# A change to a kernel

A Trainium2 kernel in raw Bass. Each change is traced through the code before it is run; then its result is given, and at the end why.

## The inputs

From the reference program:

~~~python
D_MODEL = 1024
BATCH = 1
SEQ = 512
DEPTH = 1
CHUNK = 64
D_MLSTM = D_MODEL // 2
D_POOL = D_MODEL - D_MLSTM
N_HEADS = 4
HEAD_DIM = D_MLSTM // N_HEADS
CONV_WIDTH = 4
POOL_WINDOWS = (2, 4, 8, 16)
N_POOL_GROUPS = len(POOL_WINDOWS)
POOL_GROUP_DIM = D_POOL // N_POOL_GROUPS
N_EXPERT_GROUPS = 4
EXPERTS_PER_GROUP = 8
N_EXPERTS = N_EXPERT_GROUPS * EXPERTS_PER_GROUP
TOP_K = 2
D_EXPERT = D_MODEL // 2
MOE_BLOCK = 128
EPS = 1e-6
COL_U = 0
COL_V = COL_U + D_MLSTM
COL_O = COL_V + D_MLSTM
COL_I = COL_O + D_MLSTM
COL_F = COL_I + N_HEADS
COL_P = COL_F + N_HEADS
IN_COLS = COL_P + D_POOL
DEPTH_2 = 2
N_A = DEPTH_2 // 2
N_B = DEPTH_2 - N_A
CHUNK_2 = 128
D_GATE = D_MODEL
N_GROUPS = 8
GROUP_DIM = D_GATE // N_GROUPS
N_HEADS_2 = 8
HEAD_DIM_2 = 64
V_DIM = 2 * HEAD_DIM_2
QK_WIDTH = N_HEADS_2 * 2 * HEAD_DIM_2
V_WIDTH = N_HEADS_2 * V_DIM
Q_BLOCK = 128
D_FF = int(math.ceil(8 * D_MODEL / 3 / 256) * 256)
_drawn_inputs = setup_inputs
def setup_inputs(seed=0):
    out = dict(first_inputs(seed))
    for name, value in second_inputs(seed + 1).items():
        if name != "x":
            out[name + "_2"] = value
    return out
def setup_inputs(seed=0):
    import zlib
    import numpy as np
    out = dict(_drawn_inputs(seed))
    spreads = {}
    factors = {'b_igate': 200.0,
     'b_router_group': 3.08,
     'b_router_expert': 2.745,
     'b_norm_2': 3.422,
     'b_lambda_2': 5.873,
     'b_subln_2': 3.441}
    for name, (base, spread) in spreads.items():
        noise = np.random.default_rng([zlib.crc32(name.encode()), seed]).standard_normal(out[name].shape)
        drawn = base * np.exp(spread * noise) if base else spread * noise
        out[name] = jnp.asarray(drawn.astype(out[name].dtype))
    for name, factor in factors.items():
        out[name] = (out[name] * factor).astype(out[name].dtype)
    return out
~~~

## The kernel

This version passes the check below. Parts that the changes do not touch are left out, as marked.

~~~python
from contextlib import ExitStack
import collections
import math
import concourse.bass as bass
from concourse import mybir
F32 = mybir.dt.float32
F32R = mybir.dt.float32r
BF16 = mybir.dt.bfloat16
I32 = mybir.dt.int32
ALU = mybir.AluOpType
ACT = mybir.ActivationFunctionType
AX = mybir.AxisListType.X
P = 128
D = 1024
T = 512
TB = 4
KC = 8
NE = 32
DE = 512
CAP = 128
NOVF = 7
NBLK = NE + NOVF
# ... lines 23 to 39 left out
    def up(self):
        self.n += 1
        return self.sem, 1
    def now(self):
        return self.sem, self.n
class Ring:
    def __init__(self, S, banks):
        self.S, self.banks, self.groups, self.counts = S, banks, {}, {}
# ... lines 48 to 50 left out
    def plan(self, name, n, freed="bank_act", full="mm", on=None, start=0):
        for i in range(start, start + n):
            values = []
            for sem in (full, freed):
                self.counts[sem] = self.counts.get(sem, 0) + 1
                values += [sem, self.counts[sem]]
            turn = self.turn if on is None else on
            z = self.kept[name, i] if (name, i) in self.kept else turn.popleft()
            self.groups[name, i] = values + [z, self.last[z]]
            self.last[z] = (name, i)
            if (name, i) not in self.kept:
                turn.append(z)
    def back(self, name, i=0):
        self.turn.append(self.kept[name, i])
    def bank(self, name, i=0):
        return self.banks[self.groups[name, i][4]]
    def full(self, name, i=0):
        g = self.groups[name, i]
        return self.S(g[0]), g[1]
    def done(self, name, i=0):
        g = self.groups[name, i]
        return self.S(g[2]), g[3]
    def fill(self, name, i=0):
        return self.S(self.groups[name, i][0]), 1
    def free(self, name, i=0):
        return self.S(self.groups[name, i][2]), 1
    def claim(self, e, name, i=0):
        before = self.groups[name, i][5]
        if before is not None:
            e.wait_ge(*self.done(*before))
        return self.bank(name, i)
class Stream:
    def __init__(self, S):
        self.S, self.items, self.w, self.ends, self.index = S, [], [], {}, {}
# ... lines 85 to 99 left out
    def add(self, name, ap, a, b, gain=None):
# ... lines 101 to 131 left out
    def high(self, e, upto):
        while self.n_hi < min(upto, len(self.w)):
# ... lines 134 to 140 left out
            if gain is None:
                for c in (slice(0, n // 2), slice(n // 2, n)):
                    e.activation(hi[:, c], raw[:, c], ACT.Copy).then_inc(self.S("w_hi"), 1)
# ... lines 144 to 150 left out
    def low(self, e, upto):
        while self.n_lo < min(upto, len(self.w)):
# ... lines 153 to 156 left out
            for h, c in enumerate((slice(0, n // 2), slice(n // 2, n))):
                e.wait_ge(self.S("w_hi"), 2 * j + h + 1)
                if gain is None:
                    e.tensor_tensor(lo[:, c], raw[:, c], hi[:, c].bitcast(F32), ALU.subtract).then_inc(self.S("w_lo"), 1)
# ... lines 161 to 176 left out
def program(nc, g, out):
    ctx = ExitStack()
    with ctx:
        scope = [ctx]
        where = {}
        def sb(name, shape, dt=F32):
            t = scope[-1].enter_context(nc.sbuf_tensor(name, shape, dt))
            where[name] = nc.sbuf_base - math.prod(shape[1:]) * (2 if dt == BF16 else 4)
            return t
# ... lines 186 to 191 left out
        S = Sems(nc, ctx)
        R = Ring(S, [ctx.enter_context(nc.psum_tensor(f"ps{i}", [P, 512], F32)) for i in range(8)])
        W = Stream(S)
        def stt(e, o, x, s, y, o1, o2):
            return e.scalar_tensor_tensor(out=o, in0=x, scalar=s, in1=y, op0=o1, op1=o2)
        def mm(e, o, l, r, start, stop):
            return e.matmul(o, l, r, start=start, stop=stop, skip_group_check=True)
# ... lines 199 to 202 left out
        X = sb("X", [P, TB, D])
        XN = sb("XN", [P, TB, D])
# ... lines 205 to 209 left out
        small = sb("small", [P, 64])
# ... lines 211 to 215 left out
        DST = sb("DST", [P, NBLK], I32)
        CT = sb("CT", [1, 8], I32)
        TOK = sb("TOK", [P, NBLK], I32)
# ... lines 219 to 231 left out
        GA, S2 = sb("GA", [P, D]), sb("S2", [P, D])
        EG = sb("EG", [P, 2560])
        G2 = EG[:, 1280:1280 + D]
# ... lines 235 to 237 left out
        hT1 = [sb("hT1h", [P, KC, T], F32R), sb("hT1l", [P, KC, T], F32R)]
        UC = [XN[:, 0, 0:512], XN[:, 0, 512:1024], XN[:, 1, 0:512], XN[:, 1, 512:1024]]
        SO = [XN[:, 2, 0:512], XN[:, 2, 512:1024], XN[:, 3, 0:512], XN[:, 3, 512:1024]]
# ... lines 241 to 250 left out
        QK = [[sb(f"QK{z}{i}", [P, T]) for i in range(2)] for z in range(2)]
# ... lines 252 to 264 left out
        LG = sb("LG", [P, TB, 36])
        CI = sb("CI", [P, 275], I32)
        CJ = sb("CJ", [P, 275])
        ID = sb("ID", [P, 2, 8])
        ST_ = sb("SX", [P, 16, TB])
        W4 = sb("W4", [P, TB, 4])
# ... lines 271 to 274 left out
        AA = sb("AA", [P, TB, 32], BF16)
        ZS = sb("ZS", [P, 2, TB * 32])
        W64 = sb("W64", [P, 2, TB * 32])
        NO = sb("NO", [P, 5, 32])
        SF = sb("SF", [P, 3, 8], I32)
        IDI = sb("IDI", [P, 2, 8], I32)
# ... lines 281 to 287 stand in the diff
        pop()
        pop()
        W.raw.append(sb("raw3", [P, SLOT]))
        for i in range(2, 4):
            W.hi.append(sb(f"whi{i}", [P, SLOT], F32R))
# ... lines 293 to 308 left out
        UT = sb("UT", [P, KC, T])
        hT2 = [sb("hT2h", [P, KC, T], F32R), sb("hT2l", [P, KC, T], F32R)]
# ... lines 311 to 314 left out
        Y2 = [[XN[:, 2 * tb + k, :] for k in range(2)] for tb in range(2)]
# ... lines 316 to 319 left out
        hT3 = [sb("hT3h", [P, KC, T], F32R), sb("hT3l", [P, KC, T], F32R)]
        AT = [sb("ATh", [P, 8, T], F32R), sb("ATl", [P, 8, T], F32R)]
        pop()
        push()
        QO = sb("QO", [P, 8, T])
        KF = sb("KF", [P, 8, T])
        hT4 = [sb("hT4h", [P, KC, T], F32R), sb("hT4l", [P, KC, T], F32R)]
        O2 = sb("O2", [P, T])
# ... lines 328 to 330 left out
        hT5 = [sb("hT5h", [P, KC, T], F32R), sb("hT5l", [P, KC, T], F32R)]
        AT5 = [sb("AT5h", [P, 8, T], F32R), sb("AT5l", [P, 8, T], F32R)]
# ... lines 333 to 414 left out
        A_, V_ = "bank_act", "bank_vec"
# ... lines 416 to 435 left out
        R.plan("tf0", 1, V_, on=six, start=6)
        R.plan("tf0", 1, V_, on=seven, start=7)
# ... lines 438 to 459 left out
        R.plan("ada3", 2, XA, "mm_x", misc)
# ... lines 461 to 466 left out
        R.plan("ada4", 2, XV, "mm_x", sums)
        R.turn.remove(2)
        R.turn.remove(3)
        R.plan("wo0", TB, V_, on=four)
        W.ends[W.index["wo"][1]] = R.full("wo0", 3)
        for name in ("wo1.0", "rb", "wo1.1", "tx0", "wo1.2", "tx1", "lg0", "lg1", "wo1.3", "tx2", "tx3", "lg2", "lg3"):
            if name[:2] == "tx":
                R.plan(f"{name}.0", 1, A_)
                R.plan(f"{name}.1", 1, V_)
            else:
                R.plan(name, 1, V_)
        for i in range(2):
# ... lines 479 to 484 stand in the diff
        for n in range(NE):
            if n > 0:
                R.plan(f"et{n - 1}", 1, V_)
            R.plan(f"eg{n}", 1, A_)
            W.mid(W.index[f"eg{n}"][0])
# ... lines 490 to 494 left out
            if n + 1 < NE:
                R.plan(f"x{n + 1}", 2, V_)
            R.plan(f"eu{n}", 1, V_)
            W.mid(W.index[f"eu{n}"][0])
            W.ends[W.index[f"eu{n}"][1]] = R.full(f"eu{n}")
        R.plan(f"et{NE - 1}", 1, V_)
# ... lines 501 to 503 left out
        R.plan("jn", 2 * TB, V_)
        R.plan("tf1", 8, V_)
# ... lines 506 to 509 left out
        for name, gi in GORDER:
            R.plan(f"{name}.{gi // 2}.{gi % 2}", 1, A_ if name == "gu" else V_)
        for i in range(4):
            W.ends[W.index["gu"][i]] = R.full(f"gu.{i}.1")
        for h in range(2):
            n_plan(f"go{h}", "go", W.index["go"][2 * h:2 * h + 2], V_)
        def ffn_plan(l):
            R.plan(f"tf{2 if l == 0 else 4}", 8, V_)
            ng = nd = 0
            for f0, fn in FG:
                for f in range(0, fn, 2):
                    R.plan(f"fg{l}.{ng}", 2, A_)
                    W.ends[W.index[f"fg{l}"][ng]] = R.full(f"fg{l}.{ng}", 1)
                    R.plan(f"fu{l}.{ng}", 2, V_)
                    W.ends[W.index[f"fu{l}"][ng]] = R.full(f"fu{l}.{ng}", 1)
                    ng += 1
                for h in range(2):
                    js = W.index[f"fd{l}"][nd:nd + 2]
                    if nd < 10:
                        n_plan(f"fd{l}.{f0}.{h}", "fd", js, V_)
# ... lines 530 to 576 left out
        R.turn = collections.deque(sorted(R.turn, key=lambda z: (z == late, z in turned or z in sums)))
# ... lines 578 to 594 left out
        def rms_act(e, c, tb):
            e.activation(XN[:, tb, :], X[:, tb, :], ACT.Square, scale=D ** -0.5, accum_out=small[:, tb:tb + 1]).then_inc(
# ... lines 597 to 605 left out
        def normalize_vec(e, c, *tbs):
            for tb in tbs or range(TB):
                e.wait_ge(S("rstd"), 4 * c + tb + 1)
                e.tensor_scalar(XN[:, tb, :], X[:, tb, :], small[:, 8 + tb:9 + tb], None, ALU.mult).then_inc(S("xn"), 1)
        norm_of = [0, None, 4, 5, 6]
        def features_pe(e, c, lo=0, hi=KC):
            for kc in range(lo, hi):
                b = R.claim(e, f"tf{c}", kc)
                for tb in range(TB):
                    if kc == 0:
                        e.wait_ge(S("xn"), 4 * norm_of[c] + tb + 1)
# ... lines 617 to 623 left out
        def late_features_pe(e, c):
# ... lines 625 to 632 left out
            def rows(tb):
                return S("xn"), SECOND[tb] if c == 1 else 4 * norm_of[c] + tb + 1
            for tb in range(3):
                e.wait_ge(*rows(tb))
# ... lines 637 to 649 left out
        def features_act(e, c, hT, gain):
            for kc in range(KC):
                e.wait_ge(*R.full(f"tf{c}", kc))
                scale = 1.0 if gain is None else gain(kc)
# ... lines 654 to 811 left out
        def ada5_pe(e, *halves):
            for i in halves:
                c, h = i // 2, i % 2
                if h == 0:
                    e.wait_ge(S(f"early{c}"), 32)
                if c == 0:
                    R.claim(e, "ada5", h)
                m = mm(e, R.bank("ada5", h)[:, :], sc[:, c:c + 1].broadcast_to([P, P]), PART5[c][:, h * 512:(h + 1) * 512], c == 0, c == 7)
                if c == 7:
                    m.then_inc(*R.fill("ada5", h))
# ... lines 822 to 875 left out
        def pool_pe(e, gi):
            b = R.claim(e, "pw", gi)
            e.wait_ge(S("pool_in"), gi + 1)
            mm(e, b[:, :], WQ[:, 2, gi, :], CY[gi % 2], True, True).then_inc(*R.fill("pw", gi))
# ... lines 880 to 898 left out
        def first_pe(e):
# ... lines 900 to 911 left out
            e.wait_ge(S("c_pool"), 1)
# ... lines 913 to 942 left out
            e.wait_ge(S("c_pool"), 3)
# ... lines 944 to 977 left out
            def columns(j, k):
# ... lines 979 to 981 left out
                for c in (2 * k, 2 * k + 1):
                    at = c if j == 4 else 8 + c
                    i = mm(e, b[:, at:at + 1], acc[j % 2][:, c * P:(c + 1) * P], onesf[:, 0:1], True, True)
# ... lines 985 to 992 left out
            def bias(kc):
                i = mm(e, rb[:, 0:36], onesf[:, :], WSH[:, kc, :], kc == 0, kc == KC - 1)
# ... lines 995 to 997 left out
            turn_x1_pe(e, 0)
            rows_wo_pe(e, 2)
            turn_x1_pe(e, 1)
            rows_wo_pe(e, 3, lambda kc: logits_pe(e, kc // 4, (2 * kc % 8, 2 * kc % 8 + 1)))
            turn_x1_pe(e, 2)
# ... lines 1003 to 1011 stand in the diff
            for tb in range(TB):
                for s in range(tb + 1):
                    mm(e, b[:, tb * 32:(tb + 1) * 32], tri[:, :] if s == tb else oneb[:, :], AA[:, s, :], s == 0, s == tb)
# ... lines 1015 to 1029 stand in the diff
            for q, j in enumerate(W.index["wo"][2:4]):
                w = W.parts(j)
                for k in range(4):
                    kc = 4 * (1 - q) + k
                    if tb == 0 and k % 2 == 0:
                        e.wait_ge(*W.half(j, k // 2))
# ... lines 1036 to 1040 left out
        def turn_x1_pe(e, tb):
            e.wait_ge(S("x1"), 4 + tb + 1)
            for half in range(2):
                b = R.claim(e, f"tx{tb}.{half}")
                for k in range(4):
                    kc = 4 * half + k
                    i = e.transpose(b[:, k * P:(k + 1) * P], X[:, tb, kc * P:(kc + 1) * P], ident[:, :])
                i.then_inc(*R.fill(f"tx{tb}.{half}"))
        def logits_pe(e, tb, kcs=range(KC)):
# ... lines 1050 to 1053 left out
            for kc in kcs:
                if kc % 4 == 0:
                    e.wait_ge(*R.done(f"tx{tb}.{kc // 4}"))
                i = mm(e, R.bank(f"lg{tb}")[:, 0:36], XF[tb % 2][:, kc, :], WG[:, kc, :], kc == 0, kc == KC - 1)
            if kcs[-1] == KC - 1:
                i.then_inc(*R.fill(f"lg{tb}"))
        def first_act(e, own):
            e.dma_start(CR[:, :], g["c"].rearrange("a (r p) -> (a r) p", p=P)).then_inc(S("cr"), 16)
            for tb in range(TB):
                e.dma_start(X[:, tb, :], g["x"][0, tb * P:(tb + 1) * P, :]).then_inc(S(f"x_in{tb}"), 16)
            e.wait_ge(S("c_vec"), 2)
            e.activation(small[:, 60:61], epst[:, 0:1], ACT.Silu).then_inc(*own.up())
# ... lines 1066 to 1078 left out
            for j in range(2):
                e.activation(WIh[0][:, :, 32 * j:32 * j + 4], WIF[:, :, 4 * j:4 * j + 4], ACT.Copy).then_inc(S("wif_hi"), 1)
# ... lines 1081 to 1092 left out
            def query(h):
# ... lines 1094 to 1096 left out
                e.activation(QK[h % 2][0][:, :], R.bank(f"mq{h}")[:, :], ACT.Copy, scale=float(P) ** -0.5).then_inc(*R.free(f"mq{h}"))
# ... lines 1098 to 1108 left out
            def skip(h):
                e.wait_ge(*R.full(f"mk{h}"))
                e.activation(UC[h], UC[h], ACT.Copy, scale=col("sk", h)).then_inc(S("uc_skip"), 1)
# ... lines 1112 to 1124 left out
            e.activation(RW[2], RW[2], ACT.Exp, scale=-1.0).then_inc(*own.up())
# ... lines 1126 to 1135 left out
            e.activation(E2[:, :, :], RMC[:, 16:32].rearrange("p (a c) -> p a c", a=TB), ACT.Exp, scale=2.0).then_inc(S("e2"), 1)
# ... lines 1137 to 1139 left out
            e.dma_start(y_d.rearrange("(p a) (b n) -> p (a b) n", p=P, n=256),
                        ZR[:, :].unsqueeze(1).broadcast_to([P, 32, 256])).then_inc(S("y_zero"), 16)
# ... lines 1142 to 1167 left out
            for tb in range(TB):
                e.wait_ge(*R.full("v", tb))
                e.activation(VN[:, tb, :, 0:P], R.bank("v", tb)[:, :].rearrange("p (a c) -> p a c", a=4), ACT.Copy).then_inc(
                    *R.free("v", tb))
            for gi in range(4):
                e.wait_ge(*R.done("pw", gi))
                e.activation(hT1[0][:, 4 + gi, :], PT[:, gi, 16:528], ACT.Copy).then_inc(S("mix_hi"), 1)
            W.high(e, W.index["wo"][1] + 1)
            def squares(h):
                for i in range(2):
                    e.wait_ge(*R.full(f"su{h}", i))
                    for k in range(2):
                        tb = 2 * i + k
                        e.activation(QK[h // 2][h % 2][:, tb * P:(tb + 1) * P], R.bank(f"su{h}", i)[:, k * (P + 1):k * (P + 1) + P],
                                     ACT.Square, scale=P ** -0.5, accum_out=HS[:, h, 0, tb:tb + 1]).then_inc(S("h_sq"), 1)
            def mix_high(h):
                e.wait_ge(S("hh"), h + 1)
                e.activation(hT1[0][:, h, :], UC[h], ACT.Copy).then_inc(S("mix_hi"), 1)
            squares(0)
            squares(1)
            e.dma_start(G2, g["norm2_g"].partition_broadcast(P).rearrange("p a d -> p (a d)")).then_inc(S("g2"), 16)
# ... lines 1189 to 1196 left out
            e.activation(small[:, 60:61], epst[:, 0:1], ACT.Exp).then_inc(*own.up())
            def turned(tb):
# ... lines 1199 to 1201 left out
                e.activation(XF[tb % 2][:, 0:4, :], R.bank(f"tx{tb}.0")[:, :].rearrange("p (c n) -> p c n", c=4),
                             ACT.Copy).then_inc(*R.free(f"tx{tb}.0"))
# ... lines 1204 to 1206 left out
            mean_square(0)
            turned(0)
            mean_square(1)
            turned(1)
            mean_square(2)
# ... lines 1212 to 1221 stand in the diff
            e.memset(epst[:, 0:1], EPS).then_inc(S("c_vec"), 1)
            e.memset(epst[:, 1:2], -0.5).then_inc(S("c_vec"), 1)
            e.memset(oneb[:, :], 1.0).then_inc(S("c_vec"), 1)
            for a in AR:
                e.memset(a[:, :].bitcast(F32), 0.0).then_inc(S("c_vec"), 1)
# ... lines 1227 to 1237 left out
            stt(e, modc[:, 8:16], R.bank("ada1")[:, 0:8], 1.0, VT[:, vec["n1"]:vec["n1"] + 8], ALU.add, ALU.mult).then_inc(
# ... lines 1239 to 1245 left out
            for j in range(2):
                s = slice(32 * j, 32 * j + 4)
                e.wait_ge(S("wif_hi"), j + 1)
                e.tensor_tensor(WIh[1][:, :, s], WIF[:, :, 4 * j:4 * j + 4], WIh[0][:, :, s].bitcast(F32),
                                ALU.subtract).then_inc(S("wif_lo"), 1)
            def conv(cb):
# ... lines 1252 to 1256 left out
                for t in range(3):
                    e.wait_ge(*own.now())
                    i = stt(e, cy[:, 3 - t:512], UC[cb][:, 0:509 + t], col("cw", 4 * t + cb), cy[:, 3 - t:512], ALU.mult, ALU.add)
# ... lines 1260 to 1268 left out
            def masked(h):
                e.wait_ge(*R.full(f"mM{h}"))
                if h == 0:
                    e.wait_ge(S("c_pool"), 2)
                else:
                    e.wait_ge(S("ee"), h)
                e.tensor_tensor(tmpT[0][:, :].rearrange("p (a c) -> p a c", a=4),
                                R.bank(f"mM{h}")[:, :].rearrange("p (a c) -> p a c", a=4),
                                neg[:, :].unsqueeze(1).broadcast_to([P, 4, P]), ALU.add).then_inc(S("dg"), 1)
# ... lines 1278 to 1283 left out
            def pooled(gi):
# ... lines 1285 to 1294 left out
                e.tensor_tensor(pw, pw, PT[:, gi, 16:528], ALU.subtract).then_inc(S("pool_in"), 1)
# ... lines 1296 to 1312 left out
            e.wait_ge(S("c_pool"), 5)
# ... lines 1314 to 1318 left out
            stt(e, RW[1], RW[1], 0.0, RW[2], ALU.min, ALU.subtract).then_inc(*own.up())
# ... lines 1320 to 1324 left out
            e.tensor_tensor(RW[0], RW[0], RW[3], ALU.subtract).then_inc(S("gate_r"), 1)
# ... lines 1326 to 1328 left out
            stt(e, RW[3], RW[3], -1.0, RW[2], ALU.mult, ALU.subtract).then_inc(S("gate_m"), 1)
# ... lines 1330 to 1370 left out
            def mix_low(c, x, k):
                e.wait_ge(S("mix_hi"), k)
                e.tensor_tensor(hT1[1][:, c, :], x, hT1[0][:, c, :].bitcast(F32), ALU.subtract).then_inc(S("mix_lo"), 1)
            def scaled(h):
                ms, dd, x, rs = (HS[:, h, k, :] for k in range(4))
                for i in range(2):
                    den = R.bank(f"su{h}", i)[:, 0:258].rearrange("p (a c) -> p a c", a=2)[:, :, P:P + 1]
                    e.wait_ge(S("h_sq"), 4 * h + 2 * i + 2)
                    e.tensor_copy(x[:, 2 * i:2 * i + 2].unsqueeze(2), den).then_inc(*own.up())
# ... lines 1380 to 1386 left out
                stt(e, x, dd, EPS, ms, ALU.mult, ALU.add).then_inc(S("h_var"), 1)
# ... lines 1388 to 1390 left out
                for i in range(2):
                    num = R.bank(f"su{h}", i)[:, 0:258].rearrange("p (a c) -> p a c", a=2)[:, :, 0:P]
                    e.tensor_tensor(tmpT[h % 2][:, 2 * P * i:2 * P * (i + 1)].rearrange("p (a c) -> p a c", a=2), num,
                                    rs[:, 2 * i:2 * i + 2].unsqueeze(2).broadcast_to([P, 2, P]), ALU.mult).then_inc(*R.free(f"su{h}", i))
            def finish(h):
                e.wait_ge(*R.full(f"bk{h}"))
                e.wait_ge(S("uc_skip"), h + 1)
                stt(e, UC[h], R.bank(f"bk{h}")[:, :], col("mn", h), UC[h], ALU.mult, ALU.add).then_inc(*R.free(f"bk{h}"))
# ... lines 1399 to 1417 left out
            def joined(name, i, n, hs):
# ... lines 1419 to 1424 left out
                e.tensor_tensor(X[:, n % 4, hs], X[:, n % 4, hs], t, ALU.add).then_inc(S("x1"), 1)
# ... lines 1426 to 1431 left out
            def rows(tb):
                e.wait_ge(S("rstd"), 4 + tb + 1)
                stt(e, XN[:, tb, :], X[:, tb, :], small[:, 8 + tb:9 + tb], G2[:, :], ALU.mult, ALU.mult).then_inc(*own.up())
                e.wait_ge(*own.now())
                e.tensor_tensor(XN[:, tb, :], XN[:, tb, :], S2[:, :], ALU.add).then_inc(S("xn"), 1)
            def logit(tb):
# ... lines 1438 to 1440 left out
                stt(e, LG[:, tb, :], R.bank(f"lg{tb}")[:, 0:36], small[:, 8 + tb:9 + tb], RB[:, :], ALU.mult, ALU.add).then_inc(
# ... lines 1442 to 1447 left out
            stt(e, GC[:, 0:8], b[:, 0:8], 1.0, VT[:, vec["n2"]:vec["n2"] + 8], ALU.add, ALU.mult).then_inc(*own.up())
# ... lines 1449 to 1454 left out
            for i, w in ((1, WSH), (0, WG)):
                e.tensor_tensor(w[:, :, :], WR[:, :, :], GC[:, 8 * i:8 * i + 8].unsqueeze(2).broadcast_to([P, KC, 36]), ALU.mult).then_inc(
# ... lines 1457 to 1459 left out
            for k in range(2):
                ks = slice(k * 512, (k + 1) * 512)
                e.wait_ge(*R.full("ada4", k))
                e.wait_ge(S("g2"), 16)
                stt(e, G2[:, ks], R.bank("ada4", k)[:, :], 1.0, G2[:, ks], ALU.add, ALU.mult).then_inc(*R.free("ada4", k))
            e.wait_ge(S("c_pool"), 12)
            e.tensor_copy(CJ[:, :], CI[:, :]).then_inc(*own.up())
            e.tensor_scalar(IDI[:, 1, :], CI[:, 267:275], 31, None, ALU.bitwise_and).then_inc(*own.up())
            e.tensor_scalar(IDI[:, 0, :], CI[:, 267:275], 2047 - 31, None, ALU.bitwise_and).then_inc(*own.up())
            e.wait_ge(*own.now())
            e.tensor_copy(ID[:, :, :], IDI[:, :, :]).then_inc(*own.up())
# ... lines 1471 to 1475 left out
            rows(0)
            joined("wo1.2", 0, 6, hs)
            turned(1)
            rows(1)
            logit(0)
            logit(1)
            rows(2)
            joined("wo1.3", 0, 7, hs)
# ... lines 1484 to 1490 stand in the diff
            def bc(x, n):
                return x.unsqueeze(2).broadcast_to([P, TB, n])
            def bt(x, n):
                return x.unsqueeze(1).broadcast_to([P, TB, n])
            def sx(i):
                return ST_[:, i, :]
            EJ, EB = CJ[:, 36:68], CJ[:, 68:100]
            gl = LG[:, :, 0:4]
            e.memset(NO[:, 4, :], 0.0).then_inc(*own.up())
            e.wait_ge(*R.done("lg3"))
            e.tensor_reduce(sx(0), gl, AX, ALU.max).then_inc(*own.up())
            e.wait_ge(*own.now())
            e.tensor_tensor(W4[:, :, :], gl, bc(sx(0), 4), ALU.is_equal).then_inc(*own.up())
            e.wait_ge(*own.now())
            e.tensor_tensor(W4[:, :, :], W4[:, :, :], bt(CJ[:, 0:4], 4), ALU.mult).then_inc(*own.up())
            e.wait_ge(*own.now())
            e.tensor_reduce(sx(1), W4[:, :, :], AX, ALU.max).then_inc(*own.up())
            e.wait_ge(*own.now())
            e.tensor_tensor(OG[:, :, :], W4[:, :, :], bc(sx(1), 4), ALU.not_equal).then_inc(*own.up())
            e.wait_ge(*own.now())
            for tb in range(TB):
                stt(e, LE[:, tb, :].rearrange("p (a c) -> p a c", a=4), OG[:, tb, :].unsqueeze(2).broadcast_to([P, 4, 8]), -BIG,
                    LG[:, tb, 4:36].rearrange("p (a c) -> p a c", a=4), ALU.mult, ALU.add).then_inc(*own.up())
            e.wait_ge(*own.now())
            for k in range(2):
                e.tensor_reduce(sx(4 + k), LE[:, :, :], AX, ALU.max).then_inc(*own.up())
                e.wait_ge(*own.now())
                e.tensor_tensor(W32[:, :, :], LE[:, :, :], bc(sx(4 + k), 32), ALU.is_equal).then_inc(*own.up())
                e.wait_ge(*own.now())
                e.tensor_tensor(W32[:, :, :], W32[:, :, :], bt(CJ[:, 4:36], 32), ALU.mult).then_inc(*own.up())
                e.wait_ge(*own.now())
                e.tensor_reduce(sx(6), W32[:, :, :], AX, ALU.max).then_inc(*own.up())
                e.wait_ge(*own.now())
                e.tensor_tensor(OH[:, k, :, :], W32[:, :, :], bc(sx(6), 32), ALU.is_equal).then_inc(*own.up())
                e.wait_ge(*own.now())
                if k == 0:
# ... lines 1527 to 1535 stand in the diff
            e.wait_ge(*R.full("rk"))
            CN = R.bank("rk")[:, 128:160]
# ... lines 1538 to 1544 stand in the diff
            e.wait_ge(*own.now())
            e.tensor_tensor_scan(NO[:, 1, :], NO[:, 0, :], NO[:, 4, :], 0.0, ALU.add, ALU.add).then_inc(*own.up())
            e.wait_ge(*own.now())
            e.tensor_tensor(NO[:, 2, :], NO[:, 1, :], NO[:, 0, :], ALU.subtract).then_inc(*own.up())
            e.wait_ge(*own.now())
            e.tensor_scalar(NO[:, 3, :], NO[:, 2, :], float(CAP), float((NE - 1) * CAP), ALU.mult, ALU.add).then_inc(*own.up())
            e.wait_ge(*own.now())
            e.tensor_tensor(NO[:, 3, :], NO[:, 3, :], EB, ALU.subtract).then_inc(*own.up())
            e.wait_ge(*own.now())
            stt(e, ZZ[1], RKp, float(CAP), bt(NO[:, 3, :], 32), ALU.is_ge, ALU.mult).then_inc(*R.free("rk"))
# ... lines 1555 to 1557 left out
            e.tensor_tensor(W64[:, :, :], OH[:, :, :, :].rearrange("p k t n -> p k (t n)"),
                            ZS[:, 0, :].unsqueeze(1).broadcast_to([P, 2, TB * 32]), ALU.mult).then_inc(*own.up())
            e.wait_ge(*own.now())
            SLT, SROW, SBLK = (SF[:, i, :] for i in range(3))
            e.tensor_reduce(SLT, W64[:, :, :].rearrange("p k (t n) -> p (k t) n", t=TB), AX, ALU.max).then_inc(*own.up())
            e.wait_ge(*own.now())
# ... lines 1564 to 1581 stand in the diff
            e.wait_ge(*own.now())
# ... lines 1583 to 1599 stand in the diff
            e.tensor_tensor(IE[:, :, :], NO[0:1, 1, :].unsqueeze(1).broadcast_to([1, NOVF, 32]), n_of, ALU.is_gt).then_inc(*own.up())
            e.tensor_tensor(IF_[:, :, :], NO[0:1, 2, :].unsqueeze(1).broadcast_to([1, NOVF, 32]), n_of, ALU.is_le).then_inc(*own.up())
            e.tensor_scalar(CV[:, 7:8], NO[0:1, 1, 31:32], -1.0, float(NOVF), ALU.mult, ALU.add).then_inc(*own.up())
            e.wait_ge(*own.now())
            e.tensor_tensor(IE[:, :, :], IE[:, :, :], IF_[:, :, :], ALU.mult).then_inc(*own.up())
            e.wait_ge(*own.now())
            e.tensor_tensor(IE[:, :, :], IE[:, :, :], EJ[0:1, :].unsqueeze(1).broadcast_to([1, NOVF, 32]), ALU.mult).then_inc(*own.up())
# ... lines 1607 to 1610 left out
        def first_pool(e, own):
            e.memset(ident[:, :], 0.0).then_inc(*own.up())
            e.wait_ge(*own.now())
            e.affine_select(out=ident[:, :], in_=ident[:, :], compare_op=ALU.not_equal, fill=1.0, base=0,
                            pattern=[[-1, P]], channel_multiplier=1).then_inc(S("c_pool"), 1)
# ... lines 1616 to 1619 left out
            e.affine_select(out=neg[:, :], in_=neg[:, :], compare_op=ALU.is_ge, fill=-BIG, base=0,
                            pattern=[[1, P]], channel_multiplier=-1).then_inc(S("c_pool"), 1)
# ... lines 1622 to 1624 left out
            e.affine_select(out=sv, in_=sv, compare_op=ALU.not_equal, fill=1.0, base=0,
                            pattern=[[1, 4], [0, P]], channel_multiplier=-1).then_inc(S("c_pool"), 1)
# ... lines 1627 to 1629 left out
            e.affine_select(out=tri[:, :], in_=tri[:, :], compare_op=ALU.is_gt, fill=0.0, base=0,
                            pattern=[[1, P]], channel_multiplier=-1).then_inc(S("c_pool"), 1)
            e.iota(RI[:, :], pattern=[[1, 16]], base=1, channel_multiplier=0).then_inc(S("c_pool"), 1)
# ... lines 1633 to 1659 left out
            for h in range(4):
                e.wait_ge(S("h_var"), h + 1)
                e.tensor_tensor(HS[:, h, 3, :], HS[:, h, 2, :], epst[:, 1:2].broadcast_to([P, TB]), ALU.pow).then_inc(S("h_root"), 1)
            e.wait_ge(S("hh"), 4)
            e.iota(CI[:, 0:4], pattern=[[-1, 4]], base=4, channel_multiplier=0).then_inc(S("c_pool"), 1)
            e.iota(CI[:, 4:36], pattern=[[-1, 32]], base=32, channel_multiplier=0).then_inc(S("c_pool"), 1)
            e.iota(CI[:, 36:68], pattern=[[1, 32]], base=0, channel_multiplier=0).then_inc(S("c_pool"), 1)
# ... lines 1667 to 1673 stand in the diff
            rms_pool(e, own, 1, 0, 1)
            rows_out(0)
            rms_pool(e, own, 1, 2)
# ... lines 1677 to 1683 stand in the diff
            e.indirect_dma_start(out=XN[:, n % 4, :], out_offset=None, in_=xn_d,
                                 in_offset=bass.IndirectOffsetOnAxis(ap=TOK[:, n:n + 1], axis=0),
                                 bounds_check=T - 1, oob_is_err=False).then_inc(S(f"rows{n % 4}"), 16)
        def spread(e, n):
            z = n % 2
            e.wait_ge(*R.done(f"ey{n}", 1))
# ... lines 1690 to 1702 stand in the diff
                if n < NE - 1:
                    spread(e, n)
                if n == 8:
                    gates_pool(e)
                if n == 12:
# ... lines 1708 to 1715 left out
        def gates_pool(e):
            for k in range(2):
                for tb in range(TB):
                    e.tensor_scalar(DG[:, k, tb, :], ident[:, :], small[:, 32 + 4 * k + tb:33 + 4 * k + tb], None, ALU.mult).then_inc(
                        S("weights"), 1)
        def gating_pool(e):
            for q in range(2):
                e.wait_ge(S(f"wsn{q}"), 16)
                e.affine_select(out=WSN[q], in_=WSN[q], compare_op=ALU.is_ge, fill=0.0, base=0,
                                pattern=[[0, 4], [-1, P]], channel_multiplier=1).then_inc(S("ws_masked"), 1)
        def last_rows_pool(e, own):
            e.wait_ge(S("gates_out"), 16)
            e.wait_ge(S("gates"), 2)
            e.indirect_dma_start(out=LASTG[:, 0:1], out_offset=None, in_=gate_d,
                                 in_offset=bass.IndirectOffsetOnAxis(ap=LASTI[:, 2:3], axis=0),
                                 bounds_check=2 * T - 1, oob_is_err=False).then_inc(S("gates_in"), 16)
            e.iota(HOTI[:, :], pattern=[[1, T]], base=0, channel_multiplier=0).then_inc(*own.up())
            e.tensor_copy(LASTG[:, 1:2], TOK[:, NE - 1:NE]).then_inc(*own.up())
# ... lines 1734 to 1737 left out
            e.tensor_scalar(HOT[:, :], HOT[:, :], LASTG[:, 1:2], LASTG[:, 0:1], ALU.is_equal, ALU.mult).then_inc(S("weights"), 1)
        def last_rows_vec(e, own):
            d, row, block = DST[:, NE - 1:NE], LASTI[:, 0:1], LASTI[:, 1:2]
            e.tensor_scalar(row, d, P - 1, None, ALU.bitwise_and).then_inc(*own.up())
            e.wait_ge(*own.now())
            e.tensor_tensor(block, d, row, ALU.subtract).then_inc(*own.up())
# ... lines 1744 to 1757 left out
        def gating_act(e):
            for q in range(2):
                e.wait_ge(*R.full("ws", q))
                e.activation(WS[:, 4 * q:4 * q + 4, :], R.bank("ws", q)[:, :].rearrange("p (c n) -> p c n", c=4),
                             ACT.Copy).then_inc(*R.free("ws", q))
        def turn_pe(e, n):
            e.wait_ge(S(f"rows{n % 4}"), 16 * (n // 4 + 1))
# ... lines 1765 to 1829 left out
        def turn_act(e, n):
            if n >= 2:
                e.wait_ge(*R.full(f"eu{n - 2}"))
            for half in range(2):
                e.wait_ge(*R.full(f"x{n}", half))
                e.activation(XT[n % 2][0][:, 4 * half:4 * half + 4, :],
                             R.bank(f"x{n}", half)[:, :].rearrange("p (c n) -> p c n", c=4), ACT.Copy).then_inc(S("xt_hi"), 1)
        def turn_vec(e, n):
            for half in range(2):
                hi, lo = (XT[n % 2][i][:, 4 * half:4 * half + 4, :] for i in (0, 1))
                e.wait_ge(S("xt_hi"), 2 * n + half + 1)
                e.tensor_tensor(lo, R.bank(f"x{n}", half)[:, :].rearrange("p (c n) -> p c n", c=4), hi.bitcast(F32),
                                ALU.subtract).then_inc(*R.free(f"x{n}", half))
        def out_act(e, own, n):
# ... lines 1844 to 1846 left out
            for hh in range(2):
                e.wait_ge(*R.full(f"ey{n}", hh))
                e.activation(YB[z][:, hh * 512:(hh + 1) * 512], R.bank(f"ey{n}", hh)[:, :], ACT.Copy).then_inc(*R.free(f"ey{n}", hh))
        def experts_act(e, own):
            turn_act(e, 0)
            def gated(n):
# ... lines 1853 to 1855 left out
                e.activation(GTs[0][:, :, :], R.bank(f"et{n}")[:, :].rearrange("p (c n) -> p c n", c=4),
                             ACT.Copy).then_inc(S("gt_hi"), 1)
# ... lines 1858 to 2026 left out
        def join_vec(e, own):
            def second(tb):
                e.wait_ge(S("rstd"), 8 + 2 * tb + 1)
                e.tensor_scalar(XN[:, tb, :], XN[:, tb, :], small[:, 8 + tb:9 + tb], None, ALU.mult).then_inc(S("xn"), 1)
# ... lines 2031 to 2042 left out
                e.tensor_tensor(XN[:, tb, :], X[:, tb, :], FGa[:, :], ALU.mult).then_inc(S("xn"), 1)
# ... lines 2044 to 2062 left out
        def join_pool(e, own):
            for tb in range(TB):
                m1, m2, both, w, first = (small[:, k + tb:k + tb + 1] for k in (0, 4, 8, 16, 20))
# ... lines 2066 to 2071 left out
                e.tensor_tensor(both, w, epst[:, 1:2], ALU.pow).then_inc(S("rstd"), 1)
# ... lines 2073 to 2262 left out
        def attn_pool(e, own):
# ... lines 2264 to 2266 left out
            e.affine_select(out=AB, in_=AB, compare_op=ALU.is_ge, fill=BIG, base=384, pattern=[[-1, T]],
                            channel_multiplier=1).then_inc(S("slope"), 1)
# ... lines 2269 to 2632 left out
        def attn_vec(e, own):
# ... lines 2634 to 2658 left out
            def scale(h):
# ... lines 2660 to 2845 left out
~~~

## The check

Each version is built for the chip and then run in the instruction-level simulator with its race detector on. The run must end, and the outputs must be finite and agree with the reference within bounds. A version can fail by a data race, a semaphore race, a deadlock, NaN or inf, wrong values, a read of memory that it has not written, or a refusal by the build. The simulator fills memory that was never written with NaN and refuses most reads of bytes that still belong to an earlier tile.

## Change 1, to the kernel above

~~~diff
--- before.py
+++ after.py
@@ -281,7 +281,6 @@
         RH = sb("RH", [P, 8, P], BF16)
         OB = sb("OB", [P, 8, NBLK])
         OI = [sb(f"OI{i}", [P, 8, NBLK], BF16) for i in range(2)]
-        TV = sb("TV", [P, 3, NBLK])
         IE = sb("IE", [1, NOVF, 32])
         IF_ = sb("IF", [1, NOVF, 32])
         CV = sb("CV", [1, 8])
@@ -479,6 +478,7 @@
             W.ends[W.index["wo"][2 + i]] = R.full("wo1.3")
         R.plan("rk", 1, V_)
         R.plan("tok", 1, V_)
+        R.plan("tok2", 1, V_)
         R.plan("ada5", 2, XV, "mm_x", collections.deque((2, 3)))
         R.turn.extend((2, 3))
         R.plan("x0", 2, V_)
@@ -1003,9 +1003,8 @@
             ada5_pe(e, 0, 1)
             turn_x1_pe(e, 3)
             logits_pe(e, 2)
-            ada5_pe(e, 2)
             logits_pe(e, 3)
-            ada5_pe(e, 3, 4, 5)
+            ada5_pe(e, 2, 3, 4, 5, 6, 7, 8)
             b = R.claim(e, "rk")
             e.wait_ge(S("chosen"), 1)
             e.wait_ge(S("c_pool"), 4)
@@ -1015,15 +1014,16 @@
             for s in range(TB):
                 i = mm(e, b[:, 128:160], oneb[:, :], AA[:, s, :], s == 0, s == 3)
             i.then_inc(*R.fill("rk"))
-            ada5_pe(e, 6, 7, 8, 9, 10, 11)
-            b = R.claim(e, "tok")
-            for i in range(8):
-                e.wait_ge(S("slot_row"), 1 + i // 4)
-                for k in range(2):
-                    if i == 0:
-                        e.wait_ge(S("slot_id"), k + 1)
-                    m = mm(e, b[:, 0:NBLK], RH[:, i, :], OI[k][:, i, :], i + k == 0, i + k == 8)
-            m.then_inc(*R.fill("tok"))
+            ada5_pe(e, 9, 10, 11)
+            for name, first in (("tok", 0), ("tok2", 4)):
+                b = R.claim(e, name)
+                for i in range(first, 8):
+                    e.wait_ge(S("slot_row"), 1 + i // 4)
+                    for k in range(2):
+                        if first + i == 0:
+                            e.wait_ge(S("slot_id2") if k else S("slot_id"), 1)
+                        m = mm(e, b[:, 0:NBLK], RH[:, i, :], OI[k][:, i, :], i + k == first, i + k == 8)
+                m.then_inc(*R.fill(name))
             ada5_pe(e, 12, 13, 14, 15)
         def rows_wo_pe(e, tb, between=None):
             b = R.claim(e, f"wo1.{tb}")
@@ -1212,10 +1212,12 @@
             turned(2)
             mean_square(3)
             turned(3)
-            e.wait_ge(S("g_shift"), 1)
-            e.activation(W4[:, :, :], W4[:, :, :], ACT.Exp).then_inc(S("g_exp"), 1)
-            e.wait_ge(S("e_shift"), 1)
-            e.activation(ST_[:, 7, :], ST_[:, 7, :], ACT.Exp).then_inc(S("e_exp"), 1)
+            e.wait_ge(S("rstd"), 8)
+            e.activation(XN[:, 3, :], X[:, 3, :], ACT.Copy, scale=small[:, 11:12]).then_inc(S("row3"), 1)
+            e.wait_ge(S("max_off"), 1)
+            e.activation(W4[:, :, :], W4[:, :, :], ACT.Exp).then_inc(S("gate_exp"), 1)
+            e.wait_ge(S("max_off"), 2)
+            e.activation(ST_[:, 7, :], ST_[:, 7, :], ACT.Exp).then_inc(S("gate_exp"), 1)
             W.high(e, W.index["eg0"][1] + 1)
         def first_vec(e, own):
             e.memset(onesf[:, :], 1.0).then_inc(S("c_vec"), 1)
@@ -1484,7 +1486,6 @@
             turned(2)
             turned(3)
             logit(2)
-            rows(3)
             logit(3)
             route_vec(e, own)
         def route_vec(e, own):
@@ -1527,9 +1528,9 @@
                     stt(e, LE[:, :, :], OH[:, 0, :, :], -2.0 * BIG, LE[:, :, :], ALU.mult, ALU.add).then_inc(*own.up())
                     e.wait_ge(*own.now())
             e.tensor_tensor(AA[:, :, :], OH[:, 0, :, :], OH[:, 1, :, :], ALU.add).then_inc(S("chosen"), 1)
-            e.tensor_tensor(W4[:, :, :], gl, bc(sx(0), 4), ALU.subtract).then_inc(S("g_shift"), 1)
-            e.tensor_tensor(sx(7), sx(5), sx(4), ALU.subtract).then_inc(S("e_shift"), 1)
-            e.wait_ge(S("g_exp"), 1)
+            e.tensor_tensor(W4[:, :, :], gl, bc(sx(0), 4), ALU.subtract).then_inc(S("max_off"), 1)
+            e.tensor_tensor(sx(7), sx(5), sx(4), ALU.subtract).then_inc(S("max_off"), 1)
+            e.wait_ge(S("gate_exp"), 1)
             e.tensor_reduce(sx(2), W4[:, :, :], AX, ALU.add).then_inc(*own.up())
             e.wait_ge(*own.now())
             e.reciprocal(sx(3), sx(2)).then_inc(*own.up())
@@ -1538,7 +1539,7 @@
             RKp = R.bank("rk")[:, 0:128].rearrange("p (t n) -> p t n", t=TB)
             ZZ = [ZS[:, i, :].rearrange("p (t n) -> p t n", t=TB) for i in range(2)]
             e.tensor_scalar(NO[:, 0, :], CN, float(CAP), None, ALU.is_gt).then_inc(*own.up())
-            e.tensor_tensor(ZZ[0], RKp, bt(EB, 32), ALU.add).then_inc(S("ranked"), 1)
+            e.tensor_tensor(ZZ[0], RKp, bt(EB, 32), ALU.add).then_inc(*own.up())
             for m in (2.0, 3.0):
                 e.wait_ge(*own.now())
                 stt(e, NO[:, 0, :], CN, m * CAP, NO[:, 0, :], ALU.is_gt, ALU.add).then_inc(*own.up())
@@ -1564,18 +1565,22 @@
             e.tensor_scalar(SROW, SLT, CAP - 1, None, ALU.bitwise_and).then_inc(*own.up())
             e.wait_ge(*own.now())
             e.tensor_tensor(SBLK, SLT, SROW, ALU.subtract).then_inc(*own.up())
-            for k in range(2):
-                e.tensor_tensor(RH[:, 4 * k:4 * k + 4, :], bt(CI[:, 100:228], P), bc(SROW[:, 4 * k:4 * k + 4], P),
-                                ALU.is_equal).then_inc(S("slot_row"), 1)
-                if k == 0:
-                    e.wait_ge(*own.now())
-                    e.tensor_tensor(OB[:, :, :], CI[:, 228:267].unsqueeze(1).broadcast_to([P, 8, NBLK]),
-                                    SBLK.unsqueeze(2).broadcast_to([P, 8, NBLK]), ALU.is_equal).then_inc(*own.up())
-                    e.wait_ge(*own.now())
-                    for i in range(2):
-                        e.tensor_tensor(OI[i][:, :, :], OB[:, :, :], ID[:, i, :].unsqueeze(2).broadcast_to([P, 8, NBLK]),
-                                        ALU.mult).then_inc(S("slot_id"), 1)
-            e.wait_ge(S("e_exp"), 1)
+            e.tensor_tensor(RH[:, 0:4, :], bt(CI[:, 100:228], P), bc(SROW[:, 0:4], P), ALU.is_equal).then_inc(S("slot_row"), 1)
+            e.wait_ge(*own.now())
+            e.tensor_tensor(OB[:, :, :], CI[:, 228:267].unsqueeze(1).broadcast_to([P, 8, NBLK]),
+                            SBLK.unsqueeze(2).broadcast_to([P, 8, NBLK]), ALU.is_equal).then_inc(S("slots"), 1)
+            e.wait_ge(S("slots"), 1)
+            e.tensor_tensor(OI[0][:, :, :], OB[:, :, :], ID[:, 0, :].unsqueeze(2).broadcast_to([P, 8, NBLK]), ALU.mult).then_inc(
+                S("slot_id"), 1)
+            e.tensor_tensor(RH[:, 4:8, :], bt(CI[:, 100:228], P), bc(SROW[:, 4:8], P), ALU.is_equal).then_inc(S("slot_row"), 1)
+            e.wait_ge(*R.full("tok"))
+            e.tensor_scalar(TOK[:, :], R.bank("tok")[:, 0:NBLK], -1.0, 2.0 * T, ALU.mult, ALU.add).then_inc(*R.free("tok"))
+            second = CI[:, 228:267]
+            e.wait_ge(*R.full("tok2"))
+            e.tensor_scalar(second, R.bank("tok2")[:, 0:NBLK], 0.0, float(T), ALU.is_gt, ALU.mult).then_inc(*R.free("tok2"))
+            e.wait_ge(*R.done("tok2"))
+            e.tensor_tensor(DST[:, :], TOK[:, :], second, ALU.add).then_inc(S("tokens"), 1)
+            e.wait_ge(S("gate_exp"), 2)
             e.tensor_scalar(sx(8), sx(7), 1.0, None, ALU.add).then_inc(*own.up())
             e.wait_ge(*own.now())
             e.reciprocal(sx(8), sx(8)).then_inc(*own.up())
@@ -1583,17 +1588,6 @@
             e.tensor_tensor(small[:, 32:36], sx(8), sx(3), ALU.mult).then_inc(*own.up())
             e.wait_ge(*own.now())
             e.tensor_tensor(small[:, 36:40], small[:, 32:36], sx(7), ALU.mult).then_inc(S("gates"), 1)
-            v = R.bank("tok")[:, 0:NBLK]
-            none, dest, tok = (TV[:, i, :] for i in range(3))
-            e.wait_ge(*R.full("tok"))
-            e.tensor_scalar(none, v, 0.0, 8.0 * T, ALU.is_equal, ALU.mult).then_inc(*own.up())
-            e.wait_ge(*own.now())
-            stt(e, dest, v, -1.0, none, ALU.add, ALU.add).then_inc(*R.free("tok"))
-            e.wait_ge(*R.done("tok"))
-            e.tensor_scalar(tok, dest, float(T), float(-T), ALU.is_ge, ALU.mult).then_inc(*own.up())
-            e.wait_ge(*own.now())
-            e.tensor_tensor(TOK[:, :], tok, dest, ALU.add).then_inc(S("tokens"), 1)
-            e.tensor_copy(DST[:, :], dest).then_inc(S("tokens"), 1)
         def table_vec(e, own):
             EJ = CJ[:, 36:68]
             n_of = CJ[0:1, 36:36 + NOVF].unsqueeze(2).broadcast_to([1, NOVF, 32])
@@ -1667,7 +1661,7 @@
             e.iota(CI[:, 68:100], pattern=[[CAP, 32]], base=0, channel_multiplier=0).then_inc(S("c_pool"), 1)
             e.iota(CI[:, 100:228], pattern=[[1, P]], base=0, channel_multiplier=0).then_inc(S("c_pool"), 1)
             e.iota(CI[:, 228:267], pattern=[[CAP, NBLK]], base=0, channel_multiplier=0).then_inc(S("c_pool"), 1)
-            e.iota(CI[:, 267:275], pattern=[[T, 2], [P, 4]], base=1, channel_multiplier=1).then_inc(S("c_pool"), 1)
+            e.iota(CI[:, 267:275], pattern=[[0, 2], [-P, 4]], base=2 * T, channel_multiplier=-1).then_inc(S("c_pool"), 1)
             def rows_out(tb):
                 e.wait_ge(S("xn"), 4 + tb + 1)
                 e.dma_start(xn_d[tb * P:(tb + 1) * P, :], XN[:, tb, :]).then_inc(S("xn_out"), 16)
@@ -1677,7 +1671,16 @@
             rows_out(1)
             rms_pool(e, own, 1, 3)
             rows_out(2)
+            e.wait_ge(S("row3"), 1)
+            e.wait_ge(*R.done("ada4", 1))
+            e.tensor_tensor(XN[:, 3, :], XN[:, 3, :], G2[:, :], ALU.mult).then_inc(*own.up())
+            e.wait_ge(*own.now())
+            e.wait_ge(*R.done("ada3", 1))
+            e.tensor_tensor(XN[:, 3, :], XN[:, 3, :], S2[:, :], ALU.add).then_inc(S("xn"), 1)
             rows_out(3)
+            e.wait_ge(S("slots"), 1)
+            e.tensor_tensor(OI[1][:, :, :], OB[:, :, :], ID[:, 1, :].unsqueeze(2).broadcast_to([P, 8, NBLK]), ALU.mult).then_inc(
+                S("slot_id2"), 1)
         def fetch(e, n):
             if n >= 4:
                 e.wait_ge(*R.full(f"x{n - 4}", 1))
@@ -1690,13 +1693,14 @@
             e.indirect_dma_start(out=y_d, out_offset=bass.IndirectOffsetOnAxis(ap=DST[:, n:n + 1], axis=0),
                                  in_=YB[z][:, :], in_offset=None, bounds_check=2 * T - 1, oob_is_err=False).then_inc(S(f"y_out{z}"), 16)
         def experts_pool(e, own):
-            e.wait_ge(S("tokens"), 2)
+            e.wait_ge(*R.done("tok"))
             e.wait_ge(S("xn_out"), 64)
             for n in range(4):
                 fetch(e, n)
             e.wait_ge(S("gates"), 1)
             e.dma_start(gate_d.rearrange("(p i) o -> p (i o)", p=P), small[:, 32:40]).then_inc(S("gates_out"), 16)
             e.wait_ge(S("y_zero"), 16)
+            e.wait_ge(S("tokens"), 1)
             for n in range(NE):
                 if n + 4 < NE:
                     fetch(e, n + 4)
~~~

### Trace

1. Hunks in order.
   - Scratch: `TV` goes; `IE`, `IF`, `CV` move down.
   - Ring: group `tok2` is planned after `tok`, freed by `bank_vec`.
   - PE: `ada5` pieces are regrouped around `lg3` and `rk`. A loop fills `tok` (i=0..7) and `tok2` (i=4..7), with waits on `slot_row`, `slot_id`, `slot_id2`.
   - ACT: it writes `XN[:, 3, :]` after `rstd` 8 and raises `row3`. `g_shift`/`e_shift` become `max_off`, and `g_exp`/`e_exp` become `gate_exp`.
   - Vector: `rows(3)` is gone. `ranked` becomes `own`. `OB` raises `slots`, and Vector makes only `OI[0]`. `TOK`, `CI[:, 228:267]` and `DST` come from the two banks, and the gates come afterwards.
   - Pool: new id iota, row 3 multiply and add, `OI[1]`, and waits on `done("tok")` and then `tokens` 1.

2. Ring. `tok2` takes the third of the six turning banks. Planned before it are tx2.0, tx2.1, tx3.0, tx3.1, lg2, lg3. So rk follows tx2.0, tok follows tx2.1, tok2 follows tx3.0 and x0.0 follows tx3.1, and `claim` waits for each. PE fill order is rk, tok, tok2, x0; `ada5` counts on `mm_x`. Vector frees rk, tok, tok2, then x0. Counts and order agree.

3. `ada5` pieces: 0,1 / 2..8 / 9,10,11 / 12..15. All 16 appear once. Start is at c=0 and stop at c=7 for each half, in banks 2 and 3. `early3` and `early4` are now awaited before `rk`. The lines that load them are left out, so no cycle can be shown.

4. Accumulation flags. For `tok`, `i + k == 0` holds only at (0,0), and `i + k == 8` only at (7,1). For `tok2`, i runs 4..7: start holds only at (4,0), stop only at (7,1). The two groups own different banks, so the has_written clearing of one group does not reach the other (the Trainium skill's PSUM page puts that clearing at bank × quadrant).

5. Waits of that loop. At i=0, `first + i == 0` gives `slot_id` ≥ 1 for k=0 and `slot_id2` ≥ 1 for k=1. At i=3 `slot_row` ≥ 1, at i=4 and i=7 ≥ 2. Vector raises `slot_row` twice and `slot_id` once; Pool raises `slot_id2` once. For `tok2` nothing more is needed, since PE already passed those waits.

6. Arithmetic. The iota gives 1024 - 128j - p for both choices, so 1024 - t, between 513 and 1024. The mask `2047 - 31` keeps bit 10, so 1024 splits into 1024 and 0, and 513 into 512 and 1. High parts are multiples of 32 up to 1024 and low parts are at most 31, both exact in BF16. `TOK = -v + 1024`: t for a filled slot, 1024 for an empty one. Fetch bound T-1 = 511 drops 1024. The second bank holds only i=4..7, which are choice k=1 in the `(k t)` layout. A filled slot there has v ≥ 513, so `is_gt` then times 512 gives T. `DST` is t, t+512 or 1024, and bound 1023 drops the last.

7. Does an empty slot of block 31 now break the last gate lookup? `d=1024` gives row 0, block 1024. If the omitted lines form row·8 + block/128, the index is 8, inside the bound, where the old 4095 gave 1047. The fetched gate is then real, but `HOT` compares an iota of 0..511 with `TOK`=1024 and multiplies by 0. The weight stays zero.

8. Reuse of `CI[:, 228:267]`. Its reader is the `OB` instruction, which raises `slots`; Vector waits `slots` 1 before going on. `CJ` and `IDI` were made earlier. `wait_ge(*R.done("tok2"))` covers both the `TOK` write and this write, because both raise `bank_vec` from Vector in that order. Both operands of the `DST` add are I32 below 2^24, so the add is exact.

9. `OI[1]` on Pool reads `OB` and `ID`. Pool waits `slots` 1. Vector raised `slots` after `wait_ge(*own.now())`, whose count includes the `ID` copy. Operands are SBUF only, legal for Pool. PE waits `slot_id2`.

10. Row 3. ACT waits `rstd` 8, produced by `rms_pool(e, own, 1, 3)` after ACT's own `mean_square(3)`, so the earlier write of `XN[:, 3, :]` is finished. It reads `small[:, 11:12]`, the cell `rows(3)` used. Pool waits `row3`, then `done("ada4", 1)`, whose instruction is the last write of `G2`, and `done("ada3", 1)`. The write of `S2` from `ada3` is left out; the group name and its ACT semaphore fit it. The `own` wait separates Pool's two instructions, as the Trainium skill's GPSIMD page requires only across cores; here it is present anyway.

11. Is `xn` now a semaphore race, with Vector and Pool both raising it? Vector gives 5, 6, 7 through rows 0..2. Pool raises it after `rows_out(2)` waited for 7, so its increment is the eighth on every schedule. The next Vector increments come in `join_vec`, after the experts. `rows_out(3)` waits 8, and `xn_out` 64 guards the fetch into `XN`.

12. Does dropping `rows(3)` uncover `logit(3)`? It reads `small[:, 11:12]`, written by Pool, and `rows(3)` had waited `rstd` 8 before it. Vector's last printed `rstd` wait is now 7. The three lines heading `logit` are left out; whether one waits `rstd` for its tile cannot be read. If none did, this would be a data race. It stays open as the main risk, without printed proof.

13. Gate path. `max_off` 1 follows the `W4` write and 2 follows `sx(7)`, both on Vector, which completes in order. ACT waits 1, then 2, and raises `gate_exp` 1 and 2. Vector waits 1 before the reduction and 2 before `sx(8)`. The order is single-source on both semaphores.

14. `ranked` becomes `own.up()`, and the loop below waits `own.now()`, so `ZZ[0]` is better covered. No printed line waits `ranked`, and no printed line still waits `tokens` 2: Pool now waits `done("tok")` for `TOK` and `tokens` 1 before scattering from `DST`.

15. Cycle check. ACT needs Pool's `rstd` 8. Pool needs ACT's `mean_square(3)`, Vector's `xn` 7, `row3` and `slots`. Vector reaches `slots` after `gate_exp` 1, which ACT reaches after `row3`. PE then needs `slot_id2`, and Vector waits for `tok`. No cycle among printed waits. Nothing printed shows buffers that later take the place of `RH` and `OI` with guards ending at `tok` before `tok2` has read.

16. Weighing. Encoding, accumulation flags, counts and `xn` sharing all close. The riskiest new access is the ACT/Pool production of `XN[:, 3, :]`, closed by `e.wait_ge(S("row3"), 1)` and the `xn` wait of 8. The residue is a possible race on `small[:, 11:12]` in `logit(3)`, resting on unseen lines. The forecast is a pass.

Verdict before the run: it passes the check (chance of passing: 70 in 100).

### Result

The version failed with a data race.

~~~text
RaceCondition: Single-core race (core 0)
READ(small) without proper synchronization with prior op WRITE(small) which is Pool instruction #68, but this READ is only synchronized with Pool instructions through #65.
Prior Instruction I-17983 :  PL TensorTensor wait:S[pool_self]>=23 out=[dt.float32@small_set+11:[[64, 128], [1, 1]]] in=[dt.float32@small_set+11:[[64, 128], [1, 1]], dt.float32@epst_set+1:[[2, 128], [1, 1]]] op=AluOpType.pow  update:S[rstd]++1
Current Instruction I-15235 : DVE TensorScalarPtr wait:S[mm]>=49 out=[dt.float32@LG_set+108:[[144, 128], [1, 36]]] in=[dt.float32@ps6_set:[[512, 128], [1, 36]], dt.float32@small_set+11:[[64, 128], [1, 1]], dt.float32@RB_set:[[36, 128], [1, 36]]] op0=AluOpType.mult reverse0=False op1=AluOpType.add reverse1=False apply_transpose=False is_tensor_scalar_addr=False is_scalar_tensor_tensor=True is_tensor_tensor_scan=False negate_second_output=False  update:S[bank_vec]++1
~~~

## Trying a fix

Step 12 of the trace found this fault. The racing read of `small` column 11 is `logit(3)`, a Vector instruction that waits only `mm` 49; the write is Pool's `pow`, which raises `rstd`. The removed `rows(3)` held the wait for `rstd` 8, so Vector needs that wait again before `logit(3)`.

~~~diff
--- before.py
+++ after.py
@@ -1487,4 +1487,5 @@
             turned(3)
             logit(2)
+            e.wait_ge(S("rstd"), 8)
             logit(3)
             route_vec(e, own)
~~~

With `rstd` 8 awaited, Vector reads `small[:, 11:12]` only after Pool's `pow` for tile 3. Pool needs `xn` 7 at most before it, and Vector has raised that in `rows(2)`, so no cycle arises. No count or space changes. The remaining risk is a second race that the first one hid: the `CI` reuse, the left-out writer of `S2`, or later buffers placed over `RH` and `OI` while `tok2` still reads them. Chance of passing: 77 in 100.

The patched version passed the check.

The run confirms that ordering `logit(3)` behind `rstd` 8 is enough for the check; the patched version was not run on a chip. The patch cures the fault: it restores only the order that the read needs, so no part of the change and no permissible overlap is given up. The same wait could stand between `turned(3)` and `logit(2)`, but would hold `logit(2)` back without need.

## Why change 1 failed

The rule is that a wait directly orders only the engine that executes it; another engine gains from it only by a later wait that follows, directly or through another engine, from something that the first engine raised afterwards. The overview page of the Trainium skill says that the engines run in parallel and synchronize only through semaphores. Before the change, the first line of `rows`, `e.wait_ge(S("rstd"), 4 + tb + 1)`, protected the scalar that `logit` of the same tile reads. ACT's new wait for 8 orders ACT, and nothing that ACT raises after it is awaited by Vector before `logit(3)`. A chip could be harmed: a late `pow` would leave the variance or an older value in the column, giving wrong logits for the last 128 tokens. How often is not run.

The trace in hindsight. Step 12 found the pair, then left it open because the head of `logit` was unprinted, and step 16 forecast a pass. Printed code already pointed the other way. In the old order `logit(0)`, `logit(1)`, `logit(2)` and `logit(3)` each stood after `rows` of the same tile, so `logit` needed no wait of its own. The removed line was the one printed cover, and a deleted wait should have outweighed a hoped-for unseen one.

Step 2 gives the bank succession for a turn of six banks; the contents of `R.turn` are not printed, so it was assumed. Step 16 names the production of `XN[:, 3, :]` as the riskiest access although steps 10 and 11 had closed it and step 12 had called `small[:, 11:12]` the main risk.

To carry over. When a semaphore wait is removed or moved to another engine, alone or inside a helper call, list each later instruction, on the old engine or on an engine that waits for something it raises afterwards, that reads or writes what that wait covered. For each, find a wait or an explicit drain, its own or an earlier one on its engine, that still orders it, directly or through another engine; where the lines that might hold it are left out, count the order as unproved.
